# A change to a kernel

A Trainium2 kernel in Tile. Each change is traced through the code before it is run; then its result is given, and at the end why.

## The inputs

From the reference program:

~~~python
D_MODEL = 1024
BATCH = 1
SEQ = 512
DEPTH = 1
DEC_BATCH = 8
DEC_SEQ = 8
PAST_LEN = 1024
PAGE_SIZE = 128
ATTN_GROUPS = ((128, 1), (512, 4), (2048, 16))
N_GROUPS = 3
HEADS_PER_GROUP = 4
ATTN_HEAD_DIM = 128
N_ATTN_HEADS = N_GROUPS * HEADS_PER_GROUP
ATTN_QKV_W = N_ATTN_HEADS * ATTN_HEAD_DIM
ATTN_OUT_W = HEADS_PER_GROUP * ATTN_HEAD_DIM
BAND_BLOCK = 128
HG_EXPAND = 128
HG_HEADS = D_MODEL // HG_EXPAND
HG_DK = HG_EXPAND
HG_DV = D_MODEL // HG_HEADS
HG_W = HG_HEADS * HG_DK
HG_CHUNK = 64
D_FF = 4 * D_MODEL
SPLITS = [ATTN_QKV_W, 2 * ATTN_QKV_W, 3 * ATTN_QKV_W,
          3 * ATTN_QKV_W + HG_W, 3 * ATTN_QKV_W + 2 * HG_W, 3 * ATTN_QKV_W + 3 * HG_W,
          3 * ATTN_QKV_W + 4 * HG_W, 3 * ATTN_QKV_W + 4 * HG_W + D_MODEL]
N_IN = 3 * ATTN_QKV_W + 4 * HG_W + 2 * D_MODEL
DN_ALPHA = (2 * DEPTH) ** 0.25
DN_BETA = (8 * DEPTH) ** -0.25
LN_EPS = 1e-5
RMS_EPS = 1e-6
kernel_name = "hybrid_dilated_attn_hgrn2_decoder_step"
F32 = jnp.float32
~~~

The reference program's inputs, by name, type and shape:

~~~text
x_prompt: float32 [1, 512, 1024]
x_sample: float32 [8, 8, 1024]
c_prompt: float32 [1, 1024]
c_sample: float32 [8, 1024]
cache_kv_w128: float32 [1, 8, 128, 2, 4, 128]
cache_kv_w512: float32 [1, 8, 512, 2, 4, 128]
cache_kv_w2048: float32 [1, 8, 1024, 2, 4, 128]
state_hgrn: float32 [1, 8, 8, 128, 128]
w_ada: float32 [1, 1024, 6144]
b_ada: float32 [1, 6144]
w_in: float32 [1, 1024, 10752]
lb_param: float32 [2, 1024]
hg_norm_w: float32 [1, 128]
w_branch_a: float32 [1, 512, 1024]
w_branch_b: float32 [1, 1024, 1024]
w_out: float32 [1, 1024, 1024]
ln1_g: float32 [1, 1024]
ln1_b: float32 [1, 1024]
w_up: float32 [1, 1024, 4096]
b_up: float32 [1, 4096]
w_down: float32 [1, 4096, 1024]
b_down: float32 [1, 1024]
ln2_g: float32 [1, 1024]
ln2_b: float32 [1, 1024]
~~~

## The kernel

This version passes the check below. Parts that the changes do not touch are left out, as marked.

~~~python
import math
from collections import deque
from contextlib import ExitStack
import numpy as np
import concourse.bass as bass
import concourse.tile as tile
from concourse import mybir
from concourse._compat import with_exitstack
F32 = mybir.dt.float32
F32R = mybir.dt.float32r
U8 = mybir.dt.uint8
AF = mybir.ActivationFunctionType
OP = mybir.AluOpType
AX = mybir.AxisListType
D = 1024
KT = D // 128
NP = 512
NB = 8
NTK = 8
NS = NB * NTK
NT = NP + NS
HF = NT // 2
NH = 4
DIL = (1, 4, 16)
CACHE = (128, 512, 1024)
NEG = -1.0e30
ALPHA = 2.0 ** 0.25
LN_EPS = 1e-5
# ... lines 29 to 39 stand in the diff
TRD = 900
LND = 1200
APART = 6
LNQ = 3200
NPG = 64
AHEAD_K = 8
LN2 = 2500
# ... lines 47 to 53 stand in the diff
    i = np.arange(128)[:, None]
    j = np.arange(128)[None, :]
    c[:, C_ID:C_ID + 128] = np.eye(128, dtype=np.float32)
    st = 128 + i - np.arange(256)[None, :]
    c[:, C_M0:C_M0 + 256] = np.where((st >= 0) & (st <= 128), -st, NEG)
    c[:, C_M1:C_M1 + 128] = np.where(i >= j, -4.0 * (i - j), NEG)
    c[:, C_M2:C_M2 + 128] = np.where((i >= j) & ((i - j) % 4 == 0), -4.0 * (i - j), NEG)
# ... lines 61 to 66 stand in the diff
            if g == 0:
                steps = 128 + t - j[0]
                ok = j[0] >= t
            elif g == 1:
                steps = 128 + t // 4 - j[0]
# ... lines 72 to 75 left out
            c[p, C_SBC + g * 128:C_SBC + (g + 1) * 128] = np.where(
                ok, -sl * (DIL[g] * steps).astype(np.float32), np.float32(NEG))
        for p in range(128):
            h, t, b = p // 32, p // 4 % 8, p % 4
            for e in range(2):
                row = np.full(64, NEG, np.float32)
                for t2 in range(t + 1):
# ... lines 83 to 92 stand in the diff
    for n, h in enumerate(LEVELS):
        if h == 0:
            m[:, n] = i == j
        else:
            m[:, n] = (j // h == i // h + 1) & ((i // h) % 2 == 0)
    return c, m
class Engine:
    done, read, clock = {}, {}, {}
    top = 0.0
# ... lines 102 to 104 left out
    def enter(self, outs, ins, cost, latency=0.0, size=0):
        c = Engine
# ... lines 107 to 123 left out
    def when(cls, t):
        end, _, lat = cls.done.get(t.tensor.name, (0.0, None, 0.0))
        return end + lat
    def __getattr__(self, op):
        f = getattr(self.eng, op)
        def call(out, *args, **kw):
# ... lines 130 to 146 left out
            else:
                end = self.enter(outs, aps, self.fixed + self.rate * out.free_size(), 60.0)
                Engine.top = max(Engine.top, end)
            return f(out, *args, **kw)
        return call
class Side:
    def __init__(self, classes, rho):
        self.cls = [deque(c) for c in classes]
        self.of = {n: i for i, c in enumerate(classes) for n in c}
        self.turn = list(self.of)
        self.lanes = {n: deque() for n in self.of}
        self.ready = {n: 0.0 for n in self.of}
        self.rho = list(rho)
        self.credit = [0.0] * len(classes)
    @property
    def now(self):
        return Engine.clock["PE"]
    def add(self, lane, gen):
        self.lanes[lane].append(gen)
    def busy(self, lanes=None):
        return any(self.lanes[n] for n in (lanes or self.lanes))
    def run(self, n):
        Engine.top = 0.0
        try:
            c, d = next(self.lanes[n][0])
        except StopIteration:
            self.lanes[n].popleft()
# ... lines 174 to 180 stand in the diff
            self.ready[n] = self.now + d
    def pump(self, main):
        for i, cls in enumerate(self.cls):
            self.credit[i] = min(self.credit[i] + main * self.rho[i], 2500.0)
            for _ in range(len(cls)):
                n = cls[0]
                cls.rotate(-1)
                if self.credit[i] > 0 and self.lanes[n] and self.ready[n] <= self.now:
                    self.run(n)
    def drain(self, lanes=None, until=None):
        names = [n for n in self.turn if lanes is None or n in lanes]
        while any(self.lanes[n] for n in names) and not (until and until()):
            self.run(min((n for n in names if self.lanes[n]), key=lambda n: self.ready[n]))
@with_exitstack
def decoder_step(ctx, tc, I, O):
    nc = tc.nc
    consts = ctx.enter_context(tc.tile_pool(name="consts", bufs=1))
    pages = ctx.enter_context(tc.tile_pool(name="pages", bufs=NPG))
    raw = ctx.enter_context(tc.tile_pool(name="raw", bufs=NRAW))
    small = ctx.enter_context(tc.tile_pool(name="small", bufs=2))
    dram = ctx.enter_context(tc.tile_pool(name="dram", bufs=1, space=bass.MemoryType.DRAM))
    psum = ctx.enter_context(tc.tile_pool(name="psum", bufs=2, space=bass.MemoryType.PSUM))
    ctx.enter_context(tc.manual_schedule())
    Engine.done, Engine.read, Engine.clock = {}, {}, {"DMA": 0.0}
    V, A = Engine(nc.vector, "DVE", 65.0, 1.05), Engine(nc.scalar, "ACT", 90.0, 0.84)
    G, PE, SP = Engine(nc.gpsimd, "POOL", 60.0, 1.85), Engine(nc.tensor, "PE", 0.0, 0.0), Engine(nc.sync, "SP", 0.0, 0.0)
    side = Side((("p", "r", "n", "a"), ("s",)), (RHO_P, RHO_S))
    def page(shape, name, dtype=F32):
        return pages.tile(shape, dtype, name=name, tag="page")
    def bank(shape, tag, bufs=2):
        return psum.tile(shape, F32, name=tag, tag=tag, bufs=bufs)
    def tiny(shape, name, bufs=2):
        return small.tile(shape, F32, name=name, tag=name, bufs=bufs)
# ... lines 214 to 216 left out
    ident = consts.tile([128, 128], F32, name="ident")
    SP.dma_start(ident, I["cst"][:, C_ID:C_ID + 128])
    cst = consts.tile([128, C_END - 128], F32, name="cst")
# ... lines 220 to 233 left out
    def unit(src, row0, nk, col0, W, blocks, tok=False):
        units.append(dict(src=src, row0=row0, nk=nk, col0=col0, W=W, blocks=blocks, slots=[], w={}, tok=tok))
# ... lines 236 to 254 left out
        return sum(kk for _, kk, _ in u["slots"]) == u["nk"]
# ... lines 256 to 258 left out
    def split(u, j):
        load_more()
        if not loaded(u):
            side.drain(("a",))
# ... lines 263 to 285 left out
    def split_slot(u, j, s):
        k0, kk, t = u["slots"][s]
        hi, lo = u["w"].setdefault(j, ([], []))
        for k in range(0, kk, 4):
            src = t[:, k:k + 4, j * 128:(j + 1) * 128]
# ... lines 291 to 293 left out
            V.tensor_sub(lo[-1], src, hi[-1])
    def mm_part(w, nk, xs, h, ps, ks):
# ... lines 296 to 298 left out
        for k in ks:
            for m, (ww, xi) in enumerate(seq):
                PE.matmul(ps, ww[k // 4][:, k % 4], xs[xi][k][:, h * HF:(h + 1) * HF],
                          start=(k == 0 and m == 0), stop=(k == nk - 1 and m == 2))
                n += 1
                if n % 8 == 0 and n < 3 * len(ks):
                    side.pump(8 * 123.0)
    def mm_half(w, nk, xs, h, ps):
        mm_part(w, nk, xs, h, ps, range(nk))
    TERMS = ((0, 0), (1, 0), (0, 1))
    def rows_of(c):
        return 128 if c < 4 else NS
    def nothing(k):
        pass
    def mm_tokens(w, xs, toks, ks, before=nothing, cols=slice(0, 512), tag="lin", n=128):
        ps = bank([n, 512], tag)[:, cols]
        for k in ks:
            before(k)
            for m, (xi, wi) in enumerate(TERMS):
                PE.matmul(ps, toks(xs[xi][k]), w[k][wi][:, cols], start=(k == ks[0] and m == 0),
                          stop=(k == ks[-1] and m == 2))
            if k % 2 and k < ks[-1]:
                side.pump(6 * 219.0)
        return ps
# ... lines 323 to 335 stand in the diff
            for k in ks:
                u["w"].pop(k)
            if j > 5:
                blk["after"](u.pop("out"))
    def run_block(u, j):
        blk = u["blocks"][j]
        if u["tok"]:
            return run_tokens(u, j)
        for h in range(2):
            ps = bank([128, HF], "lin")
            mm_half(u["w"][j], u["nk"], blk["x"], h, ps)
            blk["evac"](h, ps)
            side.pump(8 * 123.0)
        u["w"].pop(j)
        if blk.get("after"):
            blk["after"]()
    def hv(t, h):
        return t[:, h * HF:(h + 1) * HF]
    cT = consts.tile([128, KT, 32], F32, name="cT")
    G.memset(cT, 0.0)
    csg = consts.tile([72, 128], F32, name="csg")
    A.activation(csg, ctile, AF.Tanh, scale=0.5)
    V.scalar_tensor_tensor(csg, csg, 1.0, ctile, op0=OP.add, op1=OP.mult)
    V.tensor_scalar(csg, csg, 0.5, None, op0=OP.mult)
    pv = bank([128, 256], "tr")
    PE.transpose(pv[:, 128:200], csg, ident[:72, :72])
    PE.transpose(pv[:, 0:128], vecs, ident)
    V.tensor_copy(cT[:, :, 0:9], pv[:, 128:200].rearrange("p (k n) -> p k n", n=9))
    vT = consts.tile([128, 128], F32, name="vT")
# ... lines 365 to 370 left out
    V.tensor_scalar(hnw, vcol(V_HN, 0), 0.5, None, op0=OP.mult)
# ... lines 372 to 384 left out
        units.append(dict(src=I["w_ada"][0], row0=0, nk=8, col0=s * 512, W=512, blocks=[None], slots=[], w={}, ada=s, tok=False))
    def ada_load(s):
        wk = [page([128, 2, 256], "wada") for _ in range(KT)]
        for k in range(KT):
            src = I["w_ada"][0][k * 128:(k + 1) * 128, 0:2048].rearrange("p (a c) -> p a c", a=2)
            SP.dma_start(wk[k], src[:, :, s * 256:(s + 1) * 256])
        return [w.rearrange("p a c -> p (a c)") for w in wk]
    def ada(s, wk=None, u=None):
# ... lines 393 to 399 left out
        pa = bank([128, 512], "tr")
# ... lines 401 to 408 left out
        pm = bank([128, 4, 128], "tr")
# ... lines 410 to 418 left out
        V.tensor_add(m, mt, b.to_broadcast(list(mt.shape)))
# ... lines 420 to 424 left out
    def msam(part, k):
        return mod[:, part * 8 + k, 1:9][:, :, None].to_broadcast([128, NB, NTK])
    def sm(ap):
        return ap.rearrange("p (b t) -> p b t", t=NTK)
    w_in = I["w_in"][0]
    QKV = 1536
    U_hi, U_lo = [None] * KT, [None] * KT
    u_x = (U_hi, U_lo)
    attn = [None] * NH
    At_hi, At_lo = [None] * NH, [None] * NH
# ... lines 435 to 437 left out
    qs = [consts.tile([128, NH, NS], F32, name=f"qs{g}") for g in range(3)]
    ks = [consts.tile([128, NH, NS], F32, name=f"ks{g}") for g in range(2)]
    vsam = {}
    stat_p = consts.tile([128, 3, 4, 2, NH], F32, name="stat_p")
    osc = [dram.tile([NH, NP, 128], F32, name=f"osc{g}") for g in range(2)]
    ssc = [dram.tile([NP, 8], F32, name=f"ssc{g}") for g in range(2)]
    xsc = dram.tile([KT, 128, NT], F32, name="xsc")
    ssam = dram.tile([3, 2, 128, 4, 128], F32, name="ssam")
# ... lines 446 to 455 stand in the diff
    qt, kt_, vt = {}, {}, {}
    att_done = [0]
    cache_in = [I["cache_kv_w128"], I["cache_kv_w512"], I["cache_kv_w2048"]]
    out_p = [O[2], O[3], O[4]]
    out_s = [O[6], O[7], O[8]]
    kmax = [128, 512, 512]
    cmask = [C_M0, C_M1, C_M2]
    def toks(t, g, c):
        return t[:, NP:NT] if c == 4 else t[:, c * 128:(c + 1) * 128] if g == 0 else t[:, c:NP:4]
# ... lines 465 to 470 left out
    def prompt_att(g, h):
        q, k, vtm = qt.pop((g, h)), kt_.pop((g, h)), vt[g]
        if h == NH - 1:
            vt.pop(g)
        sl = float(SLOPES[g, h])
        Mx = cst[:, cmask[g]:cmask[g] + (256 if g == 0 else 128)]
        kp = bank([128, 4, 128], "tr")
        for c in range(4):
            if g or c == 3:
                PE.transpose(kp[:, c], toks(k, g, c), ident)
        ktm = page([128, 4, 128], "ktm")
        if g:
            V.tensor_copy(ktm, kp)
# ... lines 484 to 487 left out
        nm = stat_p[:, g, :, 0, h]
        ls = stat_p[:, g, :, 1, h]
# ... lines 490 to 525 left out
        for a in range(0, len(pairs), 4):
            n = min(4, len(pairs) - a)
            tp = bank([128, 4, 128], "tr")
# ... lines 529 to 535 left out
        for n, (c, kc, _) in enumerate(pairs):
            first = n == 0 or pairs[n - 1][0] != c
# ... lines 538 to 569 left out
    def prompt_merge():
        st = tiny([128, 3, 2, 16], "stn", 1)
# ... lines 572 to 578 left out
        def load(h):
            og = [O0[h]]
            for g in (1, 2):
                t = page([128, 4, 128], "og")
                SP.dma_start(t, osc[g - 1][h].rearrange("(c i) d -> i c d", i=128))
                og.append(t)
            return og
        nxt = load(0)
        yield 0, tuple(sgs)
        for g in (1, 2):
            for x in range(2):
                V.tensor_copy(st[:, g, x].rearrange("p (h c) -> p h c", c=4),
                              sgs[g - 1][:, :, x * 4:x * 4 + 4].rearrange("p c h -> p h c"))
        w = merge_weights(st, 16)
        for h in range(NH):
            og = nxt
            if h + 1 < NH:
                nxt = load(h + 1)
            yield 0, (w, *og)
            for g in range(3):
                eng = V if g == 0 else G
                eng.tensor_mul(og[g], og[g], w[:, g, h * 4:h * 4 + 4, None].to_broadcast([128, 4, 128]))
# ... lines 601 to 603 left out
            tp = bank([128, 4, 128], "tr")
            for c in range(4):
                PE.transpose(tp[:, c], og[0][:, c], ident)
            A.activation(attn_page(h)[:, 0:NP], tp.rearrange("p a b -> p (a b)"), AF.Copy)
            yield 436, 0
        attn_parts()
    def attn_page(h):
        if attn[h] is None:
            attn[h] = page([128, NT], "attn")
# ... lines 613 to 619 stand in the diff
            exact_parts(attn[h], At_hi, At_lo, h, "at")
            yield 0, 2500
    def kv_rows(g, x, r, ap, new):
        a = ap[:, x].rearrange("r h d -> r (h d)")
        if g == 0:
            return a[0:120] if new else a
# ... lines 626 to 633 stand in the diff
            g, b, r, x = n = kv_order.popleft()
            kv[n] = page([128, 512], "kv")
# ... lines 636 to 642 stand in the diff
        qp = page([128, 2 * NH, 32], "qp")
        for e in range(2):
            V.tensor_copy(qp[:, e * NH:e * NH + NH].rearrange("p h (t b) -> p h b t", b=4),
                          qs[g][:, :, 32 * e:32 * e + 32].rearrange("p h (b t) -> p h b t", t=8))
        vn, kn = vsam.pop(g).rearrange("p h d -> p (h d)"), page([NS, NH * 128], "kns")
        tp = bank([64, NH, 128], "tr")
        for h in range(NH):
            PE.transpose(tp[:, h], ks[g % 2][:, h], ident)
        V.tensor_copy(kn, tp.rearrange("p h d -> p (h d)"))
        for x, t in enumerate((kn, vn)):
            G.dma_start(out_s[g][0, :, base:base + 8, x].rearrange("b t h d -> b t (h d)"), t)
        yield 436, 500
        for e in range(2):
            sp = bank([128, 64], "att")
            for h in range(NH):
                PE.matmul(sp[32 * h:32 * h + 32], qp[:, e * NH + h], ks[g % 2][:, h],
                          start=True, stop=True, skip_group_check=True)
            sb = tiny([128, 64], "sbn")
            on = consts.tile([128, 130], F32, name=f"on{g}{e}")
            o = C_SBN + (2 * g + e) * 64
            V.tensor_add(sb, sp, cst[:, o:o + 64])
            softmax(sb, on[:, 128:129], on[:, 129:130])
            yield 250, None
            tp = bank([64, 128], "tr")
            PE.transpose(tp, sb, ident)
            pn = tiny([64, 128], "pn")
            A.activation(pn, tp, AF.Copy)
            yield 109, None
            op = bank([128, 128], "att")
            for h in range(NH):
                PE.matmul(op[32 * h:32 * h + 32], pn[:, 32 * h:32 * h + 32], vn[:, h * 128:(h + 1) * 128],
                          start=True, stop=True, skip_group_check=True)
# ... lines 675 to 678 left out
        if sam_done[0] == 6:
            side.add("r", sample_merge())
    def softmax(sb, nm, ls):
        V.tensor_reduce(nm, sb, axis=AX.X, op=OP.max)
        V.tensor_scalar(nm, nm, -1.0, None, op0=OP.mult)
        A.activation(sb, sb, AF.Exp, bias=nm, accum_out=ls)
    def pick(dst, src, col, first=None):
        for n in range(4):
            part, m = src[:, n], cst[:, col + n:col + n + 1]
            if n or first is not None:
                V.scalar_tensor_tensor(dst, part, m, dst if n else first, op0=OP.mult, op1=OP.add)
# ... lines 690 to 777 stand in the diff
            m = tiny([128, 2], "mm")
            for n, t in enumerate(parts):
                V.tensor_copy(st[:, 0:2, n], t[:, 128:130])
            V.tensor_reduce(m[:, 0:1], st[:, 0], axis=AX.X, op=OP.min)
            V.tensor_scalar(st[:, 0], st[:, 0], m[:, 0:1], -1.0, op0=OP.subtract, op1=OP.mult)
            A.activation(st[:, 0], st[:, 0], AF.Exp)
            V.tensor_mul(st[:, 2], st[:, 0], st[:, 1])
            V.tensor_reduce(m[:, 1:2], st[:, 2], axis=AX.X, op=OP.add)
            V.reciprocal(m[:, 1:2], m[:, 1:2])
            V.tensor_scalar(st[:, 0], st[:, 0], m[:, 1:2], None, op0=OP.mult)
            o = tiny([128, 128], "omg")
            V.tensor_scalar(o, parts[0][:, 0:128], st[:, 0, 0:1], None, op0=OP.mult)
            for n in range(1, 6):
                V.scalar_tensor_tensor(o, parts[n][:, 0:128], st[:, 0, n:n + 1], o, op0=OP.mult, op1=OP.add)
            yield 0, None
            tp = bank([128, 128], "tr")
            PE.transpose(tp, o, ident)
            for h in range(NH):
                A.activation(attn_page(h)[:, NP + e * 32:NP + e * 32 + 32].rearrange("p (b t) -> p t b", t=8),
                             tp[:, 32 * h:32 * h + 32].rearrange("p (t b) -> p t b", b=4), AF.Copy)
            yield 109, 0
        attn_parts()
    def q_block(g, h):
        t = page([128, NT], "qT")
        qt[g, h] = t
        def evac(hf, ps):
            A.activation(hv(t, hf), ps, AF.Copy, scale=QSCALE)
# ... lines 805 to 810 left out
    def lazy(maker):
        st = {}
# ... lines 813 to 820 left out
    def k_block(g, h):
        if g == 0 and h == 0:
            side.drain(("n",), lambda: (2, 1) in Onew)
# ... lines 824 to 829 left out
        def after():
            side.add("p", prompt_att(g, h))
            if h == NH - 1:
                side.add("n", new_tokens(g))
        return dict(evac=evac, after=after)
    def v_tokens(g):
        def out(c):
            return page([128, NH, 128], "vtm") if c < 4 else page([NS, NH, 128], "vns")
        def done(c, t):
# ... lines 839 to 843 left out
            elif c == 3:
                G.dma_start(dst, t)
        def after(ts):
            vsam[g] = ts.pop()
            vt[g] = ts
        return dict(out=out, done=done, after=after, toks=lambda t, c: toks(t, g, c))
# ... lines 850 to 853 left out
    for g in (2, 1, 0):
        if g == 2:
            unit(w_in, 0, 8, g * 512, 512, [bind(q_block, g, h) for h in range(NH)])
        unit(w_in, 0, 8, 2 * QKV + g * 512, 512, [v_tokens(g)] * 10, tok=True)
        for hh in (0, 2):
            if g < 2:
# ... lines 860 to 866 stand in the diff
    for t in Asam + qrm:
        G.memset(t, 0.0)
    msq = consts.tile([128, 8, 5], F32, name="msq")
    G.memset(msq, 1.0)
    rstd = consts.tile([128, 8, 5], F32, name="rstd")
    oraw = {}
    hg_done = [0]
    def hq_block(h):
        t = page([128, NT], "hq")
        hq[h] = t
# ... lines 877 to 880 left out
    def hf_block(h):
        t = page([128, NT], "hf")
        k = page([128, NT], "hk")
        hf_[h], hk[h] = t, k
# ... lines 885 to 889 left out
        def after():
            if h % 4 > 1:
                side.add("p", hgrn(h))
        return dict(evac=evac, after=after)
    def hi_tokens(h0):
        def out(c):
# ... lines 896 to 901 stand in the diff
    def ho_block(h):
        t = page([128, NT], "hso")
        hso[h] = t
        def evac(hf, ps):
# ... lines 906 to 908 left out
    def s0_load(h):
        t = [page([128, 4, 128], "S0") for _ in range(2)]
        for e in range(2):
            SP.dma_start(t[e], I["state_hgrn"][0, 4 * e:4 * e + 4, h].rearrange("b k v -> k b v"))
        return t
    S0n = {}
    def hgrn(h):
# ... lines 916 to 923 stand in the diff
                Amat.append(page([128, 4, 128], "Amat"))
                V.memset(Amat[-1], 0.0)
        a, asm, qz = Amat[h % 2], Asam[h % 2], qrm[h % 2]
        qr = page([128, NT], "qr")
# ... lines 928 to 931 left out
        n = NT
        for lv in (2, 4, 8):
            Tl[lv] = T[:, off:off + NT // lv]
            off += NT // lv
# ... lines 936 to 944 stand in the diff
            if lv == 64:
                for c in range(4):
                    PE.matmul(ap_[0:64, c, 0:64], k[:, c * 128:c * 128 + 64], qq[:, c * 128 + 64:c * 128 + 128],
                              start=True, stop=True)
            elif lv == 32:
                for c in range(4):
                    for x in (0, 64):
                        i = c * 128 + x
                        PE.matmul(ap_[x:x + 32, c, 0:32], k[:, i:i + 32], qq[:, i + 32:i + 64], start=True, stop=True,
                                  skip_group_check=True)
# ... lines 955 to 958 left out
            if lv <= 4:
                sA = bank([64, 64], "tr")
                PE.matmul(sA, k[:, NP:NT], qq[:, NP:NT], start=True, stop=True)
                cost += 112
            if lv:
                w = NT if lv <= 4 else NP
                qv = qr[:, :w].rearrange("p (a s l) -> p a s l", s=2, l=lv)
                kv = k[:, :w].rearrange("p (a s l) -> p a s l", s=2, l=lv)
                tv = Tl[lv][:, :w // lv].rearrange("p (a s) -> p a s", s=2)
                na = w // (2 * lv)
                V.tensor_mul(qv[:, :, 1], qv[:, :, 1], tv[:, :, 0:1].to_broadcast([128, na, lv]))
                (G if lv in KPOOL else V).tensor_mul(kv[:, :, 0], kv[:, :, 0], tv[:, :, 1:2].to_broadcast([128, na, lv]))
                (G if lv in TPOOL else V).tensor_mul(Tl[2 * lv][:, :na], tv[:, :, 0], tv[:, :, 1])
            if lv == 0:
                V.copy_predicated(a, lm[:, n:n + 1, :].to_broadcast([128, 4, 128]), ap_)
                V.copy_predicated(asm, lm[0:64, n, 0:64], sA)
            elif lv < 32:
# ... lines 976 to 978 left out
                V.copy_predicated(odd(a), odd(lm[:, n:n + 1, :]).to_broadcast([128, 4, na, lv]), odd(ap_))
                if lv <= 4:
                    V.copy_predicated(asm, lm[0:64, n, 0:64], sA)
            elif lv == 32:
# ... lines 983 to 987 left out
        kp = bank([128, 4, 128], "tr")
        for c in range(4):
            PE.transpose(kp[:, c], k[:, c * 128:(c + 1) * 128], ident)
        ktm = page([128, 4, 128], "hktm")
# ... lines 992 to 999 stand in the diff
                "p (b t) -> p b t", t=8)[:, 0:16:5], qr[:, NP + 32 * e:NP + 32 * e + 32].rearrange("p (b t) -> p b t", t=8))
        sp = bank([128, 4, 128], "att")
        for c in range(4):
            PE.matmul(sp[:, c], ktm[:, c], vtm[c], start=True, stop=True)
# ... lines 1004 to 1009 left out
        op = bank([128, 4, 128], "att")
# ... lines 1011 to 1016 left out
        for c in range(4):
            jk = tiny([128, 128], "junk")
# ... lines 1019 to 1021 left out
        PE.matmul(os_, asm, vsm, start=True, stop=False, skip_group_check=True)
        for b in range(4):
            for e in range(2):
                PE.matmul(os_[32 * e:32 * e + 32], qz[:, 4 * e + b], S0[e][:, b], start=False, stop=(b == 3),
                          skip_group_check=True)
        ots = tiny([64, 128], "Ohs", 4)
        V.tensor_copy(ots, os_)
        jk = tiny([128, 128], "junk")
        A.activation(jk[0:64], os_, AF.Square, accum_out=msq[0:64, h, 4:5])
# ... lines 1031 to 1044 stand in the diff
            side.add("r", hgrn_out(h - 1, h))
    def hgrn_out(h0, h1):
        n = h1 - h0 + 1
        A.activation(rstd[:, h0:h1 + 1], msq[:, h0:h1 + 1], AF.Sqrt, bias=epsr, scale=1.0 / 128)
        V.reciprocal(rstd[:, h0:h1 + 1], rstd[:, h0:h1 + 1])
        yield 0, None
        for h in range(h0, h1 + 1):
            ot, ots = oraw.pop(h)
            so = hso.pop(h)
            G.tensor_mul(ot, ot, rstd[:, h, 0:4, None].to_broadcast([128, 4, 128]))
            G.tensor_scalar(ots, ots, rstd[0:64, h, 4:5], None, op0=OP.mult)
            yield 0, None
            tp = bank([128, 4, 128], "tr")
            for c in range(4):
                PE.transpose(tp[:, c], ot[:, c], ident)
# ... lines 1060 to 1062 left out
            V.scalar_tensor_tensor(hg[:, 0:NP], tp.rearrange("p a b -> p (a b)"), nw, so[:, 0:NP], op0=OP.mult, op1=OP.mult)
            yield 436, 0
            tp = bank([128, 64], "tr")
            PE.transpose(tp, ots, ident[0:64, 0:64])
            V.scalar_tensor_tensor(hg[:, NP:NT], tp, nw, so[:, NP:NT], op0=OP.mult, op1=OP.mult)
            yield 109, 0
    ada_after = {(0, 1): 4, (0, 3): 5, (2, 1): 6, (2, 3): 7, (4, 1): 8, (4, 3): 9, (6, 1): 10, (6, 3): 11}
    for hh in (0, 2, 4, 6):
        for n, (f, off) in enumerate(((hq_block, HQ), (hf_block, HFo), (None, HI), (ho_block, HO))):
            if f:
                unit(w_in, 0, 8, off + hh * 128, 256, [bind(f, hh), bind(f, hh + 1)])
            elif hh % 4 == 0:
                unit(w_in, 0, 8, off + hh * 128, 512, [hi_tokens(hh)] * 10, tok=True)
            if n % 2:
                ada_unit(ada_after[hh, n])
# ... lines 1078 to 1083 stand in the diff
            A.activation(hv(t, hf), ps, AF.Tanh, scale=0.5)
        return dict(evac=evac)
    def exact_parts(src, hi, lo, k, nm):
        hi[k] = page([128, NT], nm + "h", F32R)
        lo[k] = page([128, NT], nm + "l", F32R)
        A.activation(hi[k], src, AF.Copy)
        V.tensor_sub(lo[k], src, hi[k])
# ... lines 1091 to 1095 left out
    def bb_block(n):
        ta, tb = sga.pop(n), sgb.pop(n)
        Mg_hi[n], Mg_lo[n] = page([128, NT], "mgh", F32R), page([128, NT], "mgl", F32R)
        def evac(hf, ps):
# ... lines 1100 to 1102 left out
            A.activation(hv(Mg_hi[n], hf), t, AF.Copy)
            V.tensor_sub(hv(Mg_lo[n], hf), t, hv(Mg_hi[n], hf))
        return dict(evac=evac)
    g2m = consts.tile([128, KT, 9], F32, name="g2m")
    gbl = consts.tile([128, 2, KT], F32, name="gbl")
    b2m = consts.tile([128, KT, 9], F32, name="b2m")
    def ln1_gains():
        V.tensor_mul(g2m, mod[:, 32:40], vT[:, V_L1G:V_L1G + KT, None].to_broadcast([128, KT, 9]))
        V.tensor_mul(b2m, mod[:, 32:40], vT[:, V_L1B:V_L1B + KT, None].to_broadcast([128, KT, 9]))
# ... lines 1112 to 1115 left out
    def before_a():
        ln1_gains()
        side.drain(until=lambda: At_hi[NH - 1] is not None)
# ... lines 1119 to 1123 left out
    def before_b():
        A.activation(tiny([128, 1], "pre"), epsa, AF.Sqrt)
        side.drain()
# ... lines 1127 to 1130 left out
    def branch_units(w, nk, f, xs, before, after=None):
# ... lines 1132 to 1156 left out
    def x_load(e):
        ts = []
        for b in range(5):
            rows = 128 if b < 4 else NS
            t = page([128, 512], "xtm")
            src = I["x_prompt"][0, b * 128:(b + 1) * 128] if b < 4 else I["x_sample"].rearrange("b t d -> (b t) d")
# ... lines 1163 to 1165 left out
    def x_transposed(xtm, ks):
        for k in ks:
# ... lines 1168 to 1171 left out
            for b in range(4):
                PE.transpose(xp[:, b], xtm[b][:, c], ident)
            A.activation(t[:, 0:NP], xp.rearrange("p a b -> p (a b)"), AF.Copy)
            xsp = bank([128, NS], "tr")
            PE.transpose(xsp, xtm[4][0:64, c], ident[0:64, 0:64])
            V.tensor_copy(t[:, NP:NT], xsp)
# ... lines 1178 to 1180 left out
    def ahead(i):
        while i < len(flat):
            u, j = flat[i]
            if "ada" in u:
                if id(u) not in done_split:
                    done_split.add(id(u))
                    side.add("a", ada(u["ada"], u=u))
# ... lines 1188 to 1193 left out
    def make_u(k):
        t = page([128, NT], "u32")
        U_hi[k], U_lo[k] = page([128, NT], "uh", F32R), page([128, NT], "ul", F32R)
        x = xT[k]
        A.activation(U_hi[k][:, 0:NP], x[:, 0:NP], AF.Identity, scale=mcol(1, k), bias=mcol(0, k))
        G.tensor_mul(sm(t[:, NP:NT]), sm(x[:, NP:NT]), msam(1, k))
        G.tensor_add(sm(t[:, NP:NT]), sm(t[:, NP:NT]), msam(0, k))
# ... lines 1201 to 1206 stand in the diff
    xb = x_load(1)
    wa.append(ada_load(2))
    load_one()
    wa.append(ada_load(3))
    load_more()
    SP.dma_start(cst, I["cst"][:, 0:C_ID])
    n_early = 3
    u0 = units[0]
    early = {}
    def early_mm(k):
# ... lines 1217 to 1223 stand in the diff
        done_split.add((id(u0), j))
        split_slot(u0, j, 0)
    shift = [ada(s, w) for s, w in enumerate(wa)]
    wa.clear()
# ... lines 1228 to 1245 left out
    early_mm(KT - 1)
    shift.clear()
    for j in range(n_early):
        for h in range(2):
            u0["blocks"][j]["evac"](h, early[j, h])
        u0["w"].pop(j)
# ... lines 1252 to 1257 stand in the diff
        if "ada" in u:
            continue
        ahead(i)
        ahead(i + 1)
        if i == len(flat) - 1:
            split_once(units[n_front], 0)
        side.drain(("p",), lambda: len(side.lanes["p"]) <= BACKLOG)
        blk = u["blocks"][j]
        if blk.get("before"):
            blk["before"]()
        run_block(u, j)
        n_run += 1
        if n_run == 4:
            for e in range(2):
                t = page([128, 4, 128], "lmf")
                SP.dma_start(t, I["lmask"][:, 4 * e:4 * e + 4])
                G.tensor_copy(lm[:, 4 * e:4 * e + 4], t)
    side.drain()
    def blocks_of(us):
        return [(u, j) for u in us for j in range(4)]
    def halves_apart(blocks, xs, evac, apart, between=None, before=None):
# ... lines 1279 to 1282 left out
        for n, h in order:
# ... lines 1284 to 1290 left out
            ps = bank([128, HF], "lin")
            mm_half(u["w"][j], 8, xs, h, ps)
            evac(n, h, ps)
            if h:
                u["w"].pop(j)
            side.pump(8 * 123.0)
    def gated(dst, ps, hf, part, k):
        cols = hf if isinstance(hf, slice) else slice(hf * HF, hf * HF + HF)
        d, n = dst[:, cols], cols.stop - cols.start
        e = min(n, NP - cols.start)
        V.scalar_tensor_tensor(d[:, 0:e], ps[:, 0:e], mcol(part, k), d[:, 0:e], op0=OP.mult, op1=OP.add)
        if e < n:
            t = tiny([128, NS], "gs")
            V.tensor_mul(sm(t), sm(ps[:, e:n]), msam(part, k))
            V.tensor_add(d[:, e:n], d[:, e:n], t)
# ... lines 1306 to 1312 stand in the diff
                          skip_group_check=True)
            t = page([128, HF], "lns")
# ... lines 1315 to 1321 stand in the diff
        t = total(lambda k: hv(hT[k], h))
        yield 1200, 700
        pb = spread_sum(t)
        sq = [page([128, 2, HF], "sq") for _ in range(4)]
        for k in range(KT):
            V.tensor_sub(hv(hT[k], h), hv(hT[k], h), pb)
# ... lines 1328 to 1331 left out
        pb = spread_sum(t)
        rs = page([128, HF], "lnr")
        A.activation(rs, pb, AF.Sqrt, bias=epsa)
        V.reciprocal(rs, rs)
        yield 500, 0
        e = HF if h == 0 else NP - HF
        us = {}
        for i in range(-1, KT + 1):
            k = i + 1
            if k < KT:
                t = hv(hT[k], h)
                u = us[k] = page([128, HF], "u2t")
                if h:
                    G.tensor_mul(u[:, e:HF], t[:, e:HF], rs[:, e:HF])
                    G.tensor_mul(sm(u[:, e:HF]), sm(u[:, e:HF]), g2m[:, k, 1:9, None].to_broadcast([128, NB, NTK]))
# ... lines 1347 to 1362 left out
    side.rho[0] = 0.6
# ... lines 1364 to 1374 left out
    side.drain()
# ... lines 1376 to 1393 left out
        ps = bank([128, HF], "lin")
# ... lines 1395 to 1404 left out
    side.drain()
# ... lines 1406 to 1443 left out
    R = [[None, None] for _ in range(5)]
    def residual():
        for e in range(2):
# ... lines 1447 to 1449 left out
            tp = bank([128, 4, 128], "tr")
# ... lines 1451 to 1455 left out
        for c in range(NM // 128):
            for e in range(2):
                tp = bank([128, 4, 128], "tr")
# ... lines 1459 to 1465 left out
    for i, (u, j, xs, ev) in enumerate(seq):
# ... lines 1467 to 1482 left out
    side.drain()
    U2_hi[:] = U2_lo[:] = [None] * 8
    lgb = [[page([128, 512], "lgb") for _ in range(2)] for _ in range(2)]
    for x, nm in enumerate(("ln2_g", "ln2_b")):
# ... lines 1487 to 1500 left out
    def tokens_major(n):
# ... lines 1502 to 1504 left out
        tp = bank([128, len(cs), 128], "tr")
# ... lines 1506 to 1532 left out
    def normalize(c, last):
# ... lines 1534 to 1536 left out
        parts = ([(0, 256, G), (512, 1024, V), (256, 512, V)] if last else
                 [(0, 512, G), (512, 1024, V)])
        parts = [(R[c][a // 512][:, a % 512:a % 512 + b - a], *(lgb[x][a // 512][0:n, a % 512:a % 512 + b - a] for x in range(2)),
# ... lines 1540 to 1553 left out
    side.rho[0] = 2.0
# ... lines 1555 to 1575 left out
    def tiles(w, e):
        for c in range(NM // 128):
# ... lines 1578 to 1588 left out
            if e:
                if last:
                    side.drain()
# ... lines 1592 to 1605 left out
def laid_out(inputs):
    a = {n: np.ascontiguousarray(inputs[n]) for n in _INS if n not in ROWS and not n.startswith("c_")}
    rows = [np.asarray(inputs[n]).reshape(-1, 128) for n in ROWS]
# ... lines 1609 to 1626 left out
~~~

## The check

Each version is built for the chip and then run in the instruction-level simulator with its race detector on. The run must end, and the outputs must be finite and agree with the reference within bounds. A version can fail by a data race, a semaphore race, a deadlock, NaN or inf, wrong values, a read of memory that it has not written, or a refusal by the build. The simulator fills memory that was never written with NaN and refuses most reads of bytes that still belong to an earlier tile. Tile gives a tile its slot at its first write; tiles of one tag take their slots in the order in which the code first writes them, while other ready work may be reordered; a deadlock over slots is found when the kernel is built. The race detector takes semaphore waits and drains, with what follows from them, as order. Queue order serves between TensorE's matmuls and transposes, except in the row-tile case below; on another engine it does not order a compute instruction's write after an earlier compute instruction's read, whatever the distance. It also counts as data races, when nothing orders them, two engines on one PSUM bank and 32-partition quadrant, reads included; two matmuls from different row tiles of one tiling mode into one bank and quadrant; and two Pool instructions in which different Q7 cores both read or both write the same 16 partitions, the cores being counted from each operand's start partition. A wait on an engine's compute instruction covers its earlier compute instructions. Most reads of SBUF or PSUM bytes last written under another tensor's name are refused, padding included.

## Change 1, to the kernel above

~~~diff
--- before.py
+++ after.py
@@ -29,11 +29,12 @@
 RMS_EPS = 1e-6
 QSCALE = 128.0 ** -0.5
 SLOPES = (2.0 ** (-8.0 * np.arange(1, 13, dtype=np.float32) / 12)).astype(np.float32).reshape(3, 4)
-C_M0, C_M1, C_M2, C_SBC, C_SBN, C_BM, C_HM, C_RM, C_ID = 0, 256, 384, 512, 896, 1280, 1284, 1288, 1296
+C_M0, C_M1, C_M2, C_SBC, C_SBN, C_BM, C_RM, C_ID = 0, 256, 384, 512, 896, 1280, 1284, 1292
 C_END = C_ID + 128
 LEVELS = (0, 1, 2, 4, 8, 16, 32, 64)
-RHO_P, RHO_S = 0.75, 0.22
-LAT = 600.0
+RHO_P, RHO_S = 0.8, 0.35
+LAT = 400.0
+LATN = 800.0
 BACKLOG = 3
 HGD = 1500
 PVN, QKN = 4, 4
@@ -47,7 +48,7 @@
 SPH = 0
 KPOOL, TPOOL = (1, 2, 4, 8, 16, 32, 64), (1, 2, 4, 8, 16, 32, 64)
 NRAW = 3
-KV_AHEAD = 6
+KV_AHEAD = 8
 ROWS = {"b_ada": 0, "b_up": 48, "ln1_g": 80, "ln1_b": 88, "b_down": 96, "lb_param": 104, "hg_norm_w": 120}
 def shape_constants():
     c = np.zeros((128, C_END), np.float32)
@@ -61,6 +62,8 @@
     for g in range(3):
         for p in range(128):
             h, t = divmod(p, 32)
+            if g == 0:
+                t %= NTK
             if t >= NTK:
                 continue
             sl = SLOPES[g, h]
@@ -83,10 +86,8 @@
                     if (t - t2) % DIL[g] == 0:
                         row[(4 * e + b) * 8 + t2] = -SLOPES[g, h] * np.float32(t - t2)
                 c[p, C_SBN + (2 * g + e) * 64:C_SBN + (2 * g + e + 1) * 64] = row
-    for p in range(NS):
+    for p in range(128):
         c[p, C_BM + p // NTK % 4] = 1.0
-    for p in range(128):
-        c[p, C_HM + p // 8 % 4] = 1.0
         c[p, C_RM + p % 4] = 1.0
         c[p, C_RM + 4 + p % 8 // 2] = 1.0
     m = np.zeros((128, 8, 128), np.float32)
@@ -174,7 +175,7 @@
             return
         self.credit[self.of[n]] -= c
         if d is None:
-            self.ready[n] = Engine.top + LAT
+            self.ready[n] = Engine.top + LATN
         elif isinstance(d, tuple):
             self.ready[n] = max(Engine.when(t) for t in d) + LAT
         else:
@@ -323,13 +324,24 @@
     def run_tokens(u, j):
         blk = u["blocks"][j]
         c, ks = j % 5, range(j // 5 * 4, j // 5 * 4 + 4)
-        ps = mm_tokens(u["w"], u_x, lambda t: blk["toks"](t, c), ks, n=rows_of(c))
+        if c == 4:
+            ps = bank([128, 512], "lin")
+            for k in ks:
+                for m in range(2):
+                    PE.matmul(ps, xs[k // 4][:, k % 4], u["w"][k][m], start=(k == ks[0] and m == 0),
+                              stop=(k == ks[-1] and m == 1))
+                if k % 2 and k < ks[-1]:
+                    side.pump(4 * 219.0)
+            parts = [ps[0:NS], ps[NS:128]]
+        else:
+            parts = [mm_tokens(u["w"], u_x, lambda t: blk["toks"](t, c), ks)]
         t = blk["out"](c) if j < 5 else u["out"][c]
         if j < 5:
             u.setdefault("out", []).append(t)
-            A.activation(t, ps.rearrange("p (h d) -> p h d", d=128), AF.Copy)
-        else:
-            V.tensor_add(t, t, ps.rearrange("p (h d) -> p h d", d=128))
+            A.activation(t, parts.pop().rearrange("p (h d) -> p h d", d=128), AF.Copy)
+        for p in parts:
+            V.tensor_add(t, t, p.rearrange("p (h d) -> p h d", d=128))
+        if j >= 5:
             blk["done"](c, t)
         side.pump(6 * 219.0)
         if c == 4:
@@ -446,10 +458,8 @@
     ssst = dram.tile([3, 2, 128, 4, 2], F32, name="ssst")
     sst = consts.tile([128, 3, 2, 4, 2], F32, name="sst")
     qm = consts.tile([128, NH, 32], F32, name="qm")
-    pm0 = consts.tile([128, NH, 32], F32, name="pm0")
-    pm = consts.tile([128, NH, 8], F32, name="pm")
-    for t in (qm, pm0):
-        G.memset(t, 0.0)
+    pm = consts.tile([128, 4, NH, 8], F32, name="pm")
+    G.memset(qm, 0.0)
     Onew = {}
     O0 = [None] * NH
     merged = [0]
@@ -613,7 +623,7 @@
         return attn[h]
     def attn_parts():
         merged[0] += 1
-        if merged[0] == 2:
+        if merged[0] == 3:
             side.add("r", attn_split())
     def attn_split():
         for h in range(NH):
@@ -626,8 +636,8 @@
         if g == 1:
             return a.rearrange("(i r) e -> i r e", r=4)[0:126 if new else 128, r]
         return a[0:1024].rearrange("(m s) e -> m s e", s=16)[:, 2 * r:2 * r + 2]
-    kv_order = deque((g, b, r, x) for g in (2, 1, 0) for b in range(NB) for x in range(2)
-                     for r in range(4 if g else 1))
+    kv_order = deque([(g, b, r, x) for g in (2, 1) for b in range(NB) for x in range(2) for r in range(4)]
+                     + [(0, 4 * e + n, 0, x) for e in range(2) for x in range(2) for n in range(4)])
     kv = {}
     def kv_more():
         while kv_order and len(kv) < KV_AHEAD:
@@ -636,7 +646,7 @@
             SP.dma_start(kv[n], kv_rows(g, x, r, cache_in[g][0, b], False))
     def kv_store(g, b, r, x):
         skip = 128 - (120, 126, 128)[g]
-        SP.dma_start(kv_rows(g, x, r, out_s[g][0, b], True), kv[g, b, r, x][skip:128])
+        SP.dma_start(kv_rows(g, x, r, out_s[g][0, b], True), kv.pop((g, b, r, x))[skip:128])
     sam_done = [0]
     def new_tokens(g):
         base = CACHE[g] - (8 if g < 2 else 0)
@@ -690,88 +700,84 @@
             else:
                 V.tensor_scalar(dst, part, m, None, op0=OP.mult)
     def sample_att(g):
-        nr = 1 if g == 0 else 4
         bias = cst[:, C_SBC + g * 128:C_SBC + (g + 1) * 128]
-        p = pm if g else pm0
         kv_more()
         yield 0, 0
-        for b in range(NB):
-            V.tensor_copy(qm[:, :, 0:8], qs[g][:, :, b * 8:b * 8 + 8])
-            yield 0, tuple(kv[g, b, r, 0] for r in range(nr))
+        for c in range(NB if g else 2):
+            e, b = (c // 4, c % 4) if g else (c, 0)
+            tiles = [(g, c, r) if g else (g, 4 * c + r, 0) for r in range(4)]
+            if g:
+                V.tensor_copy(qm[:, :, 0:8], qs[g][:, :, c * 8:c * 8 + 8])
+            q = qm if g else qs[g][:, :, 32 * c:32 * c + 32]
+            yield 0, tuple(kv[t + (0,)] for t in tiles)
             kts = []
             for h in range(NH):
-                tp = bank([128, nr, 128], "st", 1)
-                for r in range(nr):
-                    PE.transpose(tp[:, r], kv[g, b, r, 0][:, h * 128:(h + 1) * 128], ident)
-                kts.append(page([128, nr, 128], "KT"))
+                tp = bank([128, 4, 128], "sx")
+                for n, t in enumerate(tiles):
+                    PE.transpose(tp[:, n], kv[t + (0,)][:, h * 128:(h + 1) * 128], ident)
+                kts.append(page([128, 4, 128], "KT"))
                 if h % 2:
                     V.tensor_copy(kts[h], tp)
                 else:
                     A.activation(kts[h], tp, AF.Copy)
-                if g or h == NH - 1:
-                    yield 109 * (nr if g else NH), (kts[h],)
-            for r in range(nr):
-                kv_store(g, b, r, 0)
-                kv.pop((g, b, r, 0))
+                yield 436, (kts[h if h == NH - 1 else max(h - 1, 0)],)
+            for t in tiles:
+                kv_store(*t, 0)
             kv_more()
-            ss = bank([128, nr, 128], "ss", 1)
+            ss = bank([128, 4, 128], "sx")
             for h in range(NH):
-                PE.matmul(ss[32 * h:32 * h + 32], qm[:, h], kts[h], start=True, stop=True, skip_group_check=True)
+                PE.matmul(ss[32 * h:32 * h + 32], q[:, h], kts[h], start=True, stop=True, skip_group_check=True)
             sb = tiny([128, 128], "sb")
-            nm, ls = (sst[:, g, b // 4, b % 4, x:x + 1] for x in range(2))
+            pick(sb, ss, C_RM + 4 * (g - 1) if g else C_BM, bias)
+            softmax(sb, *(sst[:, g, e, b, x:x + 1] for x in range(2)))
+            yield 937, None
+            tp = bank([128, 128], "sx")
+            PE.transpose(tp, sb, ident)
             if g:
-                pick(sb, ss, C_RM + 4 * (g - 1), bias)
+                V.tensor_copy(pm[:, 0], tp.rearrange("p (h t) -> p h t", t=32)[:, :, 0:8])
             else:
-                V.tensor_add(sb, ss[:, 0], bias)
-            softmax(sb, nm, ls)
-            yield 235 * nr, None
-            tp = bank([128, 128], "st", 1)
-            PE.transpose(tp, sb, ident)
-            V.tensor_copy(p[:, :, 0:8], tp.rearrange("p (h t) -> p h t", t=32)[:, :, 0:8])
+                V.tensor_copy(pm, tp.rearrange("p (h n t) -> p n h t", n=4, t=8))
             yield 109, None
-            op = bank([128, nr, 128], "ss", 1)
-            for x in range(4):
-                if g:
-                    PE.matmul(op[32 * x:32 * x + 32], p.rearrange("p h t -> p (h t)"),
-                              kv[g, b, x, 1].rearrange("p (h d) -> p h d", d=128), start=True, stop=True, skip_group_check=True)
-                else:
-                    PE.matmul(op[32 * x:32 * x + 32, 0], p[:, x], kv[g, b, 0, 1][:, x * 128:(x + 1) * 128],
-                              start=True, stop=True, skip_group_check=True)
-            for r in range(nr):
-                kv_store(g, b, r, 1)
-                kv.pop((g, b, r, 1))
+            op = bank([128, 4, 128], "sx")
+            for n, t in enumerate(tiles):
+                PE.matmul(op[32 * n:32 * n + 32], pm[:, 0 if g else n].rearrange("p h t -> p (h t)"),
+                          kv[t + (1,)].rearrange("p (h d) -> p h d", d=128), start=True, stop=True, skip_group_check=True)
+            for t in tiles:
+                kv_store(*t, 1)
             kv_more()
             od = tiny([128, 128], "od")
-            if g:
-                pick(od, op, C_HM)
-            else:
-                V.tensor_copy(od, op[:, 0])
-            G.dma_start(ssam[g, b // 4, :, b % 4], od)
-            yield 235 * nr, 0
+            pick(od, op, C_BM)
+            G.dma_start(ssam[g, e, :, b], od)
+            yield 937, 0
         for e in range(2):
             G.dma_start(ssst[g, e], sst[:, g, e])
         sam_done[0] += 1
         if sam_done[0] == 6:
             side.add("r", sample_merge())
     def sample_rows(g, e):
-        s = ssam[g, e]
-        if g == 0:
-            return [(32 * h, s.rearrange("(h x) b d -> h (x b) d", x=32)[h, 0:32]) for h in range(NH)]
-        row = 4 * 128
-        def rows(first, step, n):
-            return bass.AP(tensor=s.tensor, offset=s.offset + first * row, ap=[[step * row, 4], [128, n], [1, 128]])
-        if g == 1:
-            return [(32 * h + 16 * u, rows(8 * h + 4 * u, 33, 4)) for h in range(NH) for u in range(2)]
-        return [(32 * h, rows(8 * h, 34, 8)) for h in range(NH)]
+        s, t, row = ssam[g, e], ssst[g, e], 4 * 128
+        def rows(first, *dims):
+            return bass.AP(tensor=s.tensor, offset=s.offset + first * row, ap=[list(d) for d in dims] + [[1, 128]])
+        out = []
+        for h in range(NH):
+            if g == 0:
+                out.append((32 * h, 0, rows(8 * h, (row, 8), (32 * row, 4))))
+                out.append((32 * h, 128, bass.AP(tensor=t.tensor, offset=t.offset + 32 * h * 8, ap=[[8, 8], [64, 4], [1, 2]])))
+            elif g == 1:
+                out += [(32 * h + 16 * u, 0, rows(8 * h + 4 * u, (33 * row, 4), (128, 4))) for u in range(2)]
+            else:
+                out.append((32 * h, 0, rows(8 * h, (34 * row, 4), (128, 8))))
+        if g:
+            out.append((0, 128, t.rearrange("(h x) b d -> h (x b) d", x=32)[:, 0:32]))
+        return out
     def sample_merge():
         for e in range(2):
             parts = []
             for g in range(3):
                 t = tiny([128, 130], "om", 3)
-                for p0, rows in sample_rows(g, e):
-                    n = 16 if g == 1 else 32
-                    SP.dma_start(t[p0:p0 + n, 0:128], rows)
-                SP.dma_start(t[:, 128:130], ssst[g, e].rearrange("(h x) b d -> h (x b) d", x=32)[:, 0:32])
+                for p0, col, src in sample_rows(g, e):
+                    n = int(np.prod(src.shape[:-1]))
+                    SP.dma_start(t[p0:p0 + n, col:col + src.shape[-1]], src)
                 parts += [t, Onew[g, e]]
             yield 0, tuple(parts)
             st = tiny([128, 3, 6], "ms")
@@ -860,7 +866,7 @@
                 pair(q_block, 0, g, hh)
             pair(k_block, QKV, g, hh)
     HQ, HFo, HI, HO = 4608, 5632, 6656, 7680
-    hq, hf_, hk, hvv, hso = {}, {}, {}, {}, {}
+    hq, hf_, hk, hvv, hvp, hso = {}, {}, {}, {}, {}, {}
     Amat = []
     Asam = [consts.tile([64, 64], F32, name=f"Asam{i}") for i in range(2)]
     qrm = [consts.tile([128, NB, 32], F32, name=f"qrm{i}") for i in range(2)]
@@ -896,6 +902,14 @@
             return page([128, 4, 128], "hvtm") if c < 4 else page([NS, 4, 128], "hvs")
         def after(ts):
             hvv[h0] = ts
+            vs = ts[4]
+            for e in range(2):
+                t = page([96, 4, 128], "hvp", F32R)
+                hvp[h0, e] = t
+                own, other = slice(32 * e, 32 * e + 32), slice(32 - 32 * e, 64 - 32 * e)
+                A.activation(t[own], vs[own], AF.Copy)
+                V.tensor_sub(t[64:96], vs[own], t[own])
+                A.activation(t[other], vs[own], AF.Copy)
             for h in (h0, h0 + 1):
                 side.add("p", hgrn(h))
         return dict(out=out, done=lambda c, t: None, after=after, toks=lambda t, c: toks(t, 0, c))
@@ -916,8 +930,11 @@
         q, f, k = hq.pop(h), hf_.pop(h), hk.pop(h)
         vtm = [t[:, h % 4] for t in hvv[h - h % 4]]
         vsm = vtm.pop()
+        vparts = [hvp[h - h % 4, e][:, h % 4] for e in range(2)]
         if h % 4 == 3:
             hvv.pop(h - 3)
+            for e in range(2):
+                hvp.pop((h - 3, e))
         S0 = s0_load(h)
         if not Amat:
             for _ in range(2):
@@ -936,9 +953,6 @@
         for lv in (16, 32, 64, 128):
             Tl[lv] = T[:, off:off + NP // lv]
             off += NP // lv
-        vm = page([64, 4, 128], "vm")
-        G.tensor_mul(vm, vsm[:, None, :].to_broadcast([64, 4, 128]),
-                     cst[0:64, C_BM:C_BM + 4, None].to_broadcast([64, 4, 128]))
         for n, lv in enumerate(LEVELS):
             qq = q if lv == 0 else qr
             ap_ = bank([128, 4, 128], "att")
@@ -992,8 +1006,17 @@
         A.activation(ktm, kp, AF.Copy)
         kp = bank([64, 128], "tr")
         PE.transpose(kp, k[:, NP:NT], ident)
-        ksm = tiny([64, 128], "ksm")
-        A.activation(ksm, kp, AF.Copy)
+        ksm = small.tile([96, 2, 128], F32R, name="ksm", tag="ksm", bufs=2)
+        for e in range(2):
+            own, other = slice(32 * e, 32 * e + 32), slice(32 - 32 * e, 64 - 32 * e)
+            A.activation(ksm[own, e], kp[own], AF.Copy)
+            V.tensor_sub(ksm[other, e], kp[own], ksm[own, e])
+            A.activation(ksm[64:96, e], kp[own], AF.Copy)
+        vm = []
+        for e in range(2):
+            vm.append(page([96, 4, 128], "vm", F32R))
+            G.tensor_mul(vm[e], vparts[e][:, None, :].to_broadcast([96, 4, 128]),
+                         cst[0:96, C_BM:C_BM + 4, None].to_broadcast([96, 4, 128]))
         yield 545, None
         for e in range(2):
             V.tensor_copy(qz[:, 4 * e:4 * e + 4].rearrange("p b t -> p (b t)")[:, 0:3 * 40 + 8].rearrange(
@@ -1031,14 +1054,13 @@
         yield 213 + 8 * 110, 0
         for e in range(2):
             np_ = bank([128, 4, 128], "att")
-            r_ = slice(32 * e, 32 * e + 32)
-            PE.matmul(np_, ksm[r_], vm[r_].rearrange("p b v -> p (b v)"), start=True, stop=True)
+            PE.matmul(np_, ksm[:, e], vm[e].rearrange("p b v -> p (b v)"), start=True, stop=True)
             t8 = Tl[8][:, 64 + 4 * e:64 + 4 * e + 4]
             G.tensor_mul(S0[e], S0[e], t8[:, :, None].to_broadcast([128, 4, 128]))
             ns = page([128, 4, 128], "nS")
             V.tensor_add(ns, S0[e], np_)
             G.dma_start(O[9][0, 4 * e:4 * e + 4, h].rearrange("b k v -> k b v"), ns)
-            yield 858, 0
+            yield 216, 0
         oraw[h] = (ot, ots)
         hg_done[0] += 1
         if hg_done[0] % 2 == 0:
@@ -1078,6 +1100,8 @@
     GA, GB = 8704, 9728
     sga, sgb, mra = {}, {}, {}
     def gate_block(n, d, nm):
+        if (n, nm) == (0, "gb"):
+            attn_parts()
         t = page([128, NT], nm)
         d[n] = t
         def evac(hf, ps):
@@ -1201,6 +1225,7 @@
         V.tensor_scalar(t[:, 0:NP], x[:, 0:NP], mcol(1, k), mcol(0, k), op0=OP.mult, op1=OP.add)
         A.activation(U_hi[k][:, NP:NT], t[:, NP:NT], AF.Copy)
         V.tensor_sub(U_lo[k], t, U_hi[k])
+    xs = [page([128, 4, 128], "xs", F32R) for _ in range(2)]
     xa = x_load(0)
     load_one()
     wa = [ada_load(0), ada_load(1)]
@@ -1217,7 +1242,7 @@
         for j in range(n_early):
             for h in range(2):
                 if k == 0:
-                    early[j, h] = bank([128, HF], *(("lin", 2), ("att", 2), ("ss" if h else "st", 1))[j])
+                    early[j, h] = bank([128, HF], ("lin", "att", "sx")[j])
                 mm_part(u0["w"][j], 8, u_x, h, early[j, h], (k,))
     x_transposed(xa, range(4))
     for j in range(n_early):
@@ -1252,6 +1277,8 @@
     kv_more()
     for k in range(KT):
         SP.dma_start(xsc[k], xT[k])
+        for e, t in enumerate((U_hi[k], U_lo[k])):
+            G.tensor_copy(xs[k // 4][:, k % 4, e * NS:e * NS + NS], t[:, NP:NT])
     for i, (u, j) in enumerate(flat):
         if i < n_early:
             continue
@@ -1306,7 +1333,7 @@
     rstds = []
     def layer_norm_1(h):
         def total(src):
-            pa = bank([128, HF], "ss", 1)
+            pa = bank([128, HF], "sx")
             for k in range(KT):
                 q = k % 4
                 PE.matmul(pa[32 * q:32 * q + 32], ones_s, src(k), start=(k < 4), stop=(k >= 4),
@@ -1315,7 +1342,7 @@
             A.activation(t, pa, AF.Copy)
             return t
         def spread_sum(t):
-            pb = bank([128, HF], "st", 1)
+            pb = bank([128, HF], "sx")
             PE.matmul(pb, comb, t, start=True, stop=True)
             return pb
         yield 0, 700
~~~

### Trace

1. Hunks in order.
- Constants: `C_HM` goes; `C_RM`=1284, `C_ID`=1292; `RHO`, `LAT`, `LATN` alter trace order; `KV_AHEAD` 6→8 (tag `page`).
- Group-0 bias uses `t %= NTK`; `C_BM` now fills 128 rows.
- `run_tokens`: chunk 4 multiplies the new `xs` into a [128,512] `lin` bank.
- `pm0` goes; `pm` is [128,4,4,8]; only `qm` is memset.
- `attn_parts` threshold 2→3, third call in `gate_block`.
- `kv_order` regroups group 0; `kv_store` pops.
- `sample_att`: group 0 takes four batches a trip; PSUM tags `st`, `ss` become `sx`; writes `sst`, `ssam`, `ssst`.
- `sample_rows`/`sample_merge`: new DRAM patterns.
- `hvp`, `ksm`, `vm`: F32R, 96 partitions; state matmul with K=96.
- `xs`: two pages, filled by Pool.
- `early_mm`, `layer_norm_1`: tag `sx`.

2. PSUM. Does it fit? `lin`, `tr`, `att`, `sx` at 2 slots each make 8 banks, as 2+2+2+1+1 did. The early blocks hold `sx` twice (h=0,1), which fills both slots exactly. In `sample_att` each `sx` tile is read out before the second-next one is first written: `tp` by the copy to `kts[h]` or to `pm`, `ss` and `op` by `pick`. No slot cycle arises inside that lane.

3. `xs`. Who writes it? `G.tensor_copy(xs[k // 4][:, k % 4, e * NS:e * NS + NS], t[:, NP:NT])` for k=0..7, e=0,1 covers columns 0:64 (hi) and 64:128 (lo) of all eight slices, ahead of the block loop. Both operands start at partition 0, so each Q7 core keeps its own 16 partitions. In `run_tokens`, j=4 gives rows 0:64 = hi·(whi+wlo) and rows 64:128 = lo·(whi+wlo). `parts.pop()` hands `ps[64:128]` to the ScalarE copy, then VectorE adds `ps[0:64]`, ordered through `t`. At j=9 both halves are added, each with one SBUF and one PSUM input. The later `for i, (u, j, xs, ev)` rebinds the name only after the `flat` loop. The sum is complete.

4. `kv` keys. For g=2, c=0, the eight entries (2,0,r,x) fill `KV_AHEAD`=8. The four K pops refill the next K tiles while V is still held. At g=0, e=0, the order lists K of b=0..3, then V of b=0..3, so `kv[t + (0,)]` and `kv[t + (1,)]` both exist. The same holds for e=1 with b=4..7.

5. Group-0 values. `q = qs[0][:, :, 32c:32c+32]` has column 8n+t, so `ss` row 32h+8n+t holds query (n,t) against four key tiles. `pick` with `C_BM` selects tile p//8%4 = n, and the bias takes t = p%8. The copy `p (h n t) -> p n h t` writes all of `pm`. `op` row 32n+8h+t has head blocks in its columns, and `C_BM` selects h. `C_BM` on 128 rows equals the old `C_HM`. For g>0 only `pm[:, 0]` is written and read. The layout is consistent.

6. Merge patterns for g=0. `rows(8h, (row, 8), (32*row, 4))` reads `ssam` row 8h+t+32n, slot b=0, into partition 32h+4t+n, the (t b) order of `Onew`. Slot 0 is what `G.dma_start(ssam[g, e, :, b], od)` writes with b=0. The statistics pattern has offset 32h·8 and steps 8 and 64, so it reads row 32h+t+8n, elements 0:2, again slot 0. Largest offset: 768+56+192+1=1017 < 1024. The counts `n` are 32, 16, 32 and 128 and match the destinations.

7. `sst`. The tile is [128,3,2,4,2]; its only printed writer is `softmax(sb, *(sst[:, g, e, b, x:x + 1] ...))`. Are all bytes written before `G.dma_start(ssst[g, e], sst[:, g, e])`?
- g=2 and g=1: c=0..7 gives (e,b) = (0,0)…(0,3),(1,0)…(1,3), all slots.
- g=0: c=0 gives (0,0), c=1 gives (1,0). Slots b=1,2,3 are never written.
The old loop wrote `b // 4, b % 4` for eight b in group 0 as well. The closing DMA is unchanged and reads [128,4,2] per e: 32 bytes a partition, of which 8 are written and 24 are not. The lines around the allocation are printed, and the only memset is `G.memset(qm, 0.0)`. So the first of these DMAs for g=0 reads 768 floats of `sst` that no instruction wrote, on every schedule. Step 6 shows that slots 1..3 of `ssst[0, e]` are not read back, so the NaN fill does not reach an output. The fault is the read itself, which the check lists as a failure.

8. State update. `ksm[:, e]` holds k-hi in `own`, k-lo in `other`, k-hi in 64:96; `hvp` holds v-hi, v-hi, v-lo in the same quadrants. The K=96 product is hi·hi + lo·hi + hi·lo over tokens 32e..32e+31. For e=0 and e=1 the three slices cover partitions 0:96. The mask p//8%4 is the batch within the half in each quadrant. `V.tensor_sub(t[64:96], vs[own], t[own])` has both SBUF inputs at partition 32e, so it is not the case of inputs in different quadrants that the Trainium skill, "VectorE: DVE Perf Modes", warns of. The two matmuls formerly used row tiles 0 and 32; now both start at 0.

9. Two engines on `kp`. The third instruction (ScalarE) and the subtract (VectorE) read `kp[own]`, one bank and quadrant, with no data edge between them. The Trainium skill, "PSUM — Partial Sum Buffer", counts read against read as a collision. Tile serialises two engines' accesses to one bank within a tensor, and that orders this pair.

10. The Pool writes of F32R to `xs` and `vm` are new. The Trainium skill does not say whether Pool may write that type; a refusal at build remains an open, unproven possibility.

11. Pages. `xs` adds 2 long-lived pages, `kv` 2, `hvp` 2 to 4, `vm` 1; delaying `attn_split` postpones 8. The peak against `NPG`=64 cannot be formed from the printed lines. The position of `gate_block(0, ..., "gb")` relative to `before_a` is in lines left out.

12. Weighing. A slot deadlock or a build refusal (steps 10, 11) would come earlier in time, but neither follows from the printed lines. Values, banks and ordering close in steps 2 to 6, 8 and 9. The read in step 7 is certain on every schedule, at the end of `sample_att(0)`. The forecast is a stop at `G.dma_start(ssst[0, 0], sst[:, 0, 0])` for reading unwritten memory. If that copy is let through, the alternatives are a NaN report on it or a pass, since the NaN is never consumed.

Verdict before the run: it reads memory that it has not written, or goes out of bounds (chance of passing: 24 in 100).

### Result

The version read memory that it had not written, or went out of bounds.

~~~text
RuntimeError: Attempt to read data for sbuf tensor sst_132 (id: 28) accessed memory that's partially uninitialized
~~~

## Trying a fix

Step 7 found this fault: `sst_132` is the tile `sst`, and "partially uninitialized" matches slots 1 to 3 of group 0 in `G.dma_start(ssst[g, e], sst[:, g, e])`. The repair here copies only slots that `softmax` wrote; a memset would merely fill unused ones.

~~~diff
--- before.py
+++ after.py
@@ -751,5 +751,6 @@
             yield 937, 0
         for e in range(2):
-            G.dma_start(ssst[g, e], sst[:, g, e])
+            ns = 4 if g else 1
+            G.dma_start(ssst[g, e, :, 0:ns], sst[:, g, e, 0:ns])
         sam_done[0] += 1
         if sam_done[0] == 6:
~~~

For group 0 the copy now moves slot 0 alone, 2 written floats a partition, and `sample_rows` reads exactly elements 0:2 of each 8-float row. Groups 1 and 2 keep all four slots. No tile or page is added. The narrowed pattern should build. The remaining risk is a later race or wrong value in the merge or the new state update, which the stop may have hidden; the traced values make a pass likely. Chance of passing: 83 in 100.

The patched version passed the check.

The run confirms that, with the DMA narrowed to the written slots, the version passes; it was not run on a chip. The patch cures the fault: groups 1 and 2 still copy all four slots, and nothing of the change is given up. The risk that the forecast named, a fault in the merge or the state update hidden by the stop, did not show. The like copy to `ssam` moves only `od`, which `pick` writes whole, so no second place needs mending.

## Why change 1 failed

The rule comes from the check and its message: a DMA's read of unwritten SBUF bytes is refused even when the value is never used. In the earlier kernel the same DMA was safe, because the loop over eight batches wrote `sst[:, g, b // 4, b % 4]` for every group. By the code only the checker objects, since the stale bytes land in `ssst` slots that nothing reads back; not run on a chip.

The trace in hindsight. Step 7 decided it: its counts (8 of 32 bytes written, 768 floats unwritten) hold on recount, as does 1017 in step 6. The result settles the doubts of steps 10 and 11: the version was built and ran, so Pool writing F32R was not refused and the pages did not deadlock at 64. It also settles step 12's alternatives: the copy was refused. Step 11 rested on left-out lines. The pass of the patched version supports steps 2 to 6, 8 and 9 in the simulator only.

To carry over. When a loop is regrouped so that one case writes fewer slots of a shared tile, list the indices written for each case and compare them with the extent of every read or DMA of that tile, including copies whose extra bytes are never consumed.
